# A change to a kernel

A Trainium2 kernel in raw Bass. Each change is traced through the code before it is run; then its result is given, and at the end why.

## The inputs

From the reference program:

~~~python
D_MODEL = 1024
BATCH = 1
SEQ = 1024
DEPTH = 2
SSM_HEADS = 16
SSM_HEAD_DIM = 64
SSM_INNER = SSM_HEADS * SSM_HEAD_DIM
SSM_GROUPS = 2
SSM_STATE = 128
SSM_CONV = 5
SSM_CHUNK = 128
SSM_XBC = SSM_INNER + 2 * SSM_GROUPS * SSM_STATE
POOL_WIDTH = D_MODEL
POOL_WINDOWS = (2, 4, 8, 16)
POOL_GROUP = POOL_WIDTH // len(POOL_WINDOWS)
EVEN_IN = SSM_INNER + SSM_XBC + 2 * SSM_HEADS + POOL_WIDTH
EVEN_MIX = SSM_INNER + POOL_WIDTH
ATT_HEADS = 8
ATT_HEAD_DIM = 64
ATT_BLOCK = 128
REL_BUCKETS = 32
REL_MAX_DIST = 128
FF = 2816
FF_CONV = 3
EPS = 1e-6
N_EVEN = (DEPTH + 1) // 2
N_ODD = DEPTH // 2
kernel_name = 'hybrid_ssd_pool_diffattn_encoder'
~~~

The reference program's inputs, by name, type and shape:

~~~text
x: float32 [1, 1024, 1024]
c: float32 [1, 1024]
norm_g: float32 [2, 4, 1024]
w_ada: float32 [2, 1024, 6144]
b_ada: float32 [2, 6144]
e_w_in: float32 [1, 1024, 3616]
e_conv_w: float32 [1, 5, 1536]
e_conv_b: float32 [1, 1536]
e_dt_bias: float32 [1, 2, 16]
e_a_log: float32 [1, 2, 16]
e_d_skip: float32 [1, 16]
e_ssm_norm: float32 [1, 1024]
e_pool_w: float32 [1, 4, 256, 256]
e_pool_scale: float32 [1, 1024]
e_w_out: float32 [1, 2048, 1024]
o_w_qkv: float32 [1, 1024, 3072]
o_lam_q1: float32 [1, 64]
o_lam_k1: float32 [1, 64]
o_lam_q2: float32 [1, 64]
o_lam_k2: float32 [1, 64]
o_subln: float32 [1, 128]
o_w_o: float32 [1, 1024, 1024]
rel_table: float32 [32, 8]
f_w_up: float32 [2, 1024, 5632]
f_conv_w: float32 [2, 3, 2816]
f_conv_b: float32 [2, 2816]
f_w_down: float32 [2, 2816, 1024]
~~~

## The kernel

This version passes the check below. Parts that the changes do not touch are left out, as marked.

~~~python
from contextlib import ExitStack
import numpy as np
import concourse.bass as bass
from concourse import mybir
P = 128
SEQ = 1024
D = 1024
KT = D // P
CH = SEQ // P
HALF = 512
SSM_HEADS, SSM_HEAD_DIM, SSM_GROUPS, SSM_STATE = 16, 64, 2, 128
HPG = SSM_HEADS // SSM_GROUPS
# ... lines 13 to 15 left out
FF = 2816
EPS = 1e-6
LAM_INIT = 0.8 - 0.6 * float(np.exp(-0.3))
MASKED = -float(2 ** 100)
STRIP = 2048 - P
F32 = mybir.dt.float32
F32R = mybir.dt.float32r
ALU = mybir.AluOpType
ACT = mybir.ActivationFunctionType
ds = bass.ds
P_BADA, P_C, P_SSMN, P_PSC, P_SUBLN = 0, 96, 104, 112, 120
P_NG, P_CW = 0, 64
P_FCW, P_FCB, P_CB = 0, 66, 110
U_DT, U_U, U_XS, U_Z = 0, 1, 9, 21
# ... lines 30 to 38 stand in the diff
        base = (nc.sbuf_base + 31) // 32 * 32
        KB = 1024
        def at(name, kb, shape, dt=F32):
            return nc.alloc_sbuf_tensor_at(name, shape, dt, offset=base + int(kb * KB))
        def sem(name):
            return ctx.enter_context(nc.semaphore(name))
        X = at("x_res", 0, [P, KT, SEQ])
        Hh = at("h_hi", 32, [P, KT, SEQ], F32R)
        Hl = at("h_lo", 64, [P, KT, SEQ], F32R)
        w_raw = at("w_raw", 96, [P, 2, 1024])
        w_hi = at("w_hi", 104, [P, 2, 1024], F32R)
        w_lo = at("w_lo", 112, [P, 2, 1024], F32R)
        AR = 120
        sq_sum = at("square_sum", AR + 36.25, [P, SEQ])
# ... lines 53 to 61 left out
        ada_w0 = at("ada_w_first", 32, [P, ADA_START // 2, 8, 512])
        CPW = 1028
        cp = at("conv_in", AR + 64, [P, 2, CPW])
        ca = at("conv_acc", AR + 72.25, [P, 2, SEQ])
        UPW = 1040
        up = at("pool_in", AR, [P, 2, UPW])
        ta = at("pool_a", AR + 8.25, [P, 2, UPW])
        tb = at("pool_b", AR + 16.5, [P, 2, UPW])
        pg = at("pool_g", AR + 25, [P, 2, SEQ])
        pool_w = at("pool_w", AR + 33, [P, 8, 256])
        edge = at("pool_edge", AR + 41, [P, 4, 16])
        dt_row = at("dt_rows", AR + 42, [P, SEQ])
        MS = AR + 82
        ident = at("ident", MS, [P, P])
        ones = at("ones", MS + 0.5, [P, P])
        par = at("params", MS + 1, [P, 4, P])
        mods = at("mods", MS + 3, [P, 96])
        coef = at("coef", MS + 3.375, [P, 8, 8])
        cs_c = at("silu_c", MS + 3.625, [P, 8])
        std = at("std", MS + 3.6875, [P, 8])
        rs = at("rstd", MS + 3.75, [P, 8])
        eps = at("eps", MS + 3.8125, [P, 8])
        lamv = at("lam_v", MS + 3.875, [P, 8])
# ... lines 85 to 90 stand in the diff
            return nc.dram_tensor(name, shape, F32, kind="Internal").ap()
        z_dram = scratch("z_scratch", [KT, P, SEQ])
        yp_dram = scratch("yp_scratch", [KT, P, SEQ])
        acc_dram = scratch("acc_scratch", [KT, P, SEQ])
        o_dram = scratch("o_scratch", [ATT_HEADS, P, SEQ])
        dt_dram = scratch("dt_scratch", [32, SEQ])
        f_dram = scratch("bias_scratch", [ATT_HEADS, 2048])
        skew_dram = scratch("skew_scratch", [ATT_HEADS, P, STRIP])
        s_phase = sem("phase_done")
        s_loaded = [sem("w_loaded0"), sem("w_loaded1")]
        s_hi, s_lo, s_used = sem("w_hi_done"), sem("w_lo_done"), sem("w_used")
        s_par, s_xin = sem("params_loaded"), [sem("x_loaded0"), sem("x_loaded1")]
        s_atl, s_lam, s_f, s_fc, s_fs, s_strip = (sem("att_tables_loaded"), sem("lambda_steps"), sem("bias_rows_done"),
                                                  sem("bias_rows_copied"), sem("bias_saved"), sem("strip_loaded"))
        s_lexp = sem("lambda_exp")
        s_ident = sem("pool_constants_done")
# ... lines 107 to 111 left out
        s_adaL, s_mods = [sem("ada_loaded0"), sem("ada_loaded1")], sem("mods_done")
        s_adaP, s_adaV, s_apc, s_avc = (sem("ada_batch_pool"), sem("ada_batch_dve"), sem("ada_step_pool"),
                                        sem("ada_step_dve"))
        s_red = sem("ada_part_summed")
# ... lines 116 to 125 left out
        s_yps = [sem("yp_saved0"), sem("yp_saved1")]
        s_dts = sem("dt_saved")
# ... lines 128 to 147 left out
        def gemm_tile(pe, u0, ps, nk=KT, cw=P, m=0, rh=None, rl=None, k_wait=None, ks=None):
            s = u0 % 2
            for k in ks or range(nk):
# ... lines 151 to 154 left out
                for n in range(2):
                    o, c = ps[:, n * HALF:(n + 1) * HALF], slice(n * HALF, (n + 1) * HALF)
                    pe.matmul(o, wh, rh[:, k, c], start=(k == 0), stop=False)
                    pe.matmul(o, wh, rl[:, k, c], start=False, stop=False)
                for n in range(2):
                    o, c = ps[:, n * HALF:(n + 1) * HALF], slice(n * HALF, (n + 1) * HALF)
# ... lines 161 to 178 left out
        def o_square_dve(dve, e, k):
# ... lines 180 to 182 left out
            dve.tensor_tensor(sq_sum[:], sq_sum[:], sq[:, k % 2], ALU.add).then_inc(s_addV, 1)
# ... lines 184 to 187 left out
        def add_squares(eng, e, dst, src, added):
            eng.wait_ge(s_sq, KT * e + max(dst, src) + 1)
            eng.tensor_tensor(O[:, dst], O[:, dst], O[:, src], ALU.add).then_inc(added, 1)
        def sums_pe(pe, tile, first=True, last=True):
            for c in range(CH):
                mm = pe.matmul(pM[:, 1, c:c + 1], tile[:, c * P:(c + 1) * P], ones[:, 0:1],
                               start=(first and c == 0), stop=last, skip_group_check=True)
            if last:
                mm.then_inc(s_squ, 1)
        def rows_slot(e):
            return int(e == 5)
        def rows_pe(pe, e):
            pe.wait_ge(s_rs, e + 1)
            for c in range(CH):
                last = pe.matmul(pM[:, rows_slot(e), c * P:(c + 1) * P], rs[:, c:c + 1].to_broadcast([P, P]), ident[:],
                                 start=True, stop=True)
            last.then_inc(s_R, 1)
        def std_act(act, e):
            act.wait_ge(s_squ, e + 1)
            act.activation(std[:, 0:8], pM[:, 1, 0:8], ACT.Sqrt, bias=eps[:, 0:1], scale=1.0 / D).then_inc(s_std, 1)
# ... lines 208 to 210 left out
        def scale_dve(dve, e, src, a):
            dve.wait_ge(s_R, e + 1)
            for k in range(KT):
                dve.scalar_tensor_tensor(O[:, k], src[:, k], a(k), pM[:, rows_slot(e)], ALU.mult, ALU.mult).then_inc(s_t1, 1)
# ... lines 215 to 220 left out
        def residual(who, eng, e, g):
# ... lines 222 to 237 left out
            elif who == "dve":
                rstd_dve(eng, e)
                for k in scale_dve(eng, e, O, g):
                    if k not in RES_POOL:
                        eng.wait_ge(s_t1, KT * e + k + 1)
                        eng.tensor_tensor(X[:, k], X[:, k], O[:, k], ALU.add).then_inc(s_resV, 1)
# ... lines 244 to 250 left out
            else:
                for k in RES_POOL:
                    eng.wait_ge(s_t1, KT * e + k + 1)
                    eng.tensor_tensor(X[:, k], X[:, k], O[:, k], ALU.add).then_inc(s_resP, 1)
                    if k == 0 and not last:
                        add_squares(eng, e + 1, 0, 1, s_addP)
        def norm(who, eng, e, src, a, b, between=None):
            between = between or (lambda eng: None)
            n = splits[e]
            def lo(k, done):
# ... lines 261 to 263 left out
                if b and who == "dve":
                    i = eng.scalar_tensor_tensor(Hl[:, k], O[:, k], b(k), Hh[:, k].bitcast(F32), ALU.add, ALU.subtract)
# ... lines 266 to 308 left out
        def mod_of(layer, which):
            return lambda k: mods[:, layer * 48 + which * 8 + k:layer * 48 + which * 8 + k + 1]
        def ada_owner(b):
            if b in ADA_POOL:
                return s_adaP, ADA_POOL.index(b) + 1
            if b < ADA_START:
                return s_adaV, ADA_DVE.index(b) + 1
            return s_adaV, len(ADA_DVE) + b - ADA_START + 1
        def ada_src(eng, b):
            if b < ADA_START:
                eng.wait_ge(s_adaF[b // 2], 16)
                return ada_w0[:, b // 2, :, (b % 2) * 256:(b % 2) * 256 + 256]
            eng.wait_ge(s_adaL[b % 2], 16 * ((b - ADA_START) // 2 + 1))
            return ada_w[:, b % 2]
        def ada_dve(dve, b):
            w = ada_src(dve, b)
            n = 7 * (ada_owner(b)[1] - 1)
            for k in range(KT):
                c = cs_c[:, k:k + 1]
                if k:
                    dve.wait_ge(s_avc, n + k)
                if k == KT - 1 and b >= 2:
                    dve.wait_ge(s_red, b - 1)
                if k == 0:
                    dve.tensor_scalar(w[:, 0], w[:, 0], c, None, ALU.mult).then_inc(s_avc, 1)
                elif k < KT - 1:
                    dve.scalar_tensor_tensor(w[:, 0], w[:, k], c, w[:, 0], ALU.mult, ALU.add).then_inc(s_avc, 1)
                else:
                    dve.scalar_tensor_tensor(ada_r[b % 2][:], w[:, k], c, w[:, 0], ALU.mult, ALU.add).then_inc(s_adaV, 1)
        def ada_pool(pool, b):
            w = ada_src(pool, b)
            n = 3 * (ada_owner(b)[1] - 1)
            c = cs_c[:].rearrange("p (k o) -> p k o", o=1).to_broadcast([P, KT, 256])
            pool.tensor_tensor(w, w, c, ALU.mult).then_inc(s_apc, 1)
            pool.wait_ge(s_apc, n + 1)
            pool.tensor_tensor(w[:, 0:4], w[:, 0:4], w[:, 4:8], ALU.add).then_inc(s_apc, 1)
            pool.wait_ge(s_apc, n + 2)
            pool.tensor_tensor(w[:, 0:2], w[:, 0:2], w[:, 2:4], ALU.add).then_inc(s_apc, 1)
            pool.wait_ge(s_apc, n + 3)
            if b == ADA_POOL[0]:
                pool.wait_ge(s_addV, KT - 1)
            if b >= 2:
                pool.wait_ge(s_red, b - 1)
# ... lines 352 to 357 stand in the diff
            last.then_inc(s_red, 1)
        def ada_load(sp, b):
            if b >= ADA_START + 2:
                sp.wait_ge(*ada_owner(b - 2))
            l, c = divmod(b * 256, 6 * D)
            sp.dma_start(ada_w[:, b % 2], unit_src(io["w_ada"][l], 0, 8, c, 256)).then_inc(s_adaL[b % 2], 16)
        w_in = io["e_w_in"][0]
        w_out = io["e_w_out"][0]
        def pool_tile(j):
            return 2 * (3 - j // 2) + j % 2
        def in_cols(u):
            if u < U_U:
                return 1024 + SSM_XBC + 32 - P
            if u < U_XS:
                return 1024 + SSM_XBC + 32 + pool_tile(u - U_U) * P
            if u < U_Z:
                return 1024 + (u - U_XS) * P
            return (u - U_Z) * P
        def ada_of(u):
            if u < U_U:
                return []
            if u < U_XS:
                return [ADA_START + 2 * (u - U_U), ADA_START + 2 * (u - U_U) + 1]
# ... lines 381 to 387 stand in the diff
            def prow(tile, r0, ap):
                nonlocal n_par
                sp.dma_start(rows[r0:r0 + ap.shape[0], tile, :], ap).then_inc(s_par, 16)
                n_par += 1
            prow(0, P_BADA, io["b_ada"].rearrange("l (r c) -> (l r) c", c=P))
            prow(0, P_C, io["c"].rearrange("a (r c) -> (a r) c", c=P))
            prow(0, P_SSMN, io["e_ssm_norm"].rearrange("a (r c) -> (a r) c", c=P))
            prow(0, P_PSC, io["e_pool_scale"].rearrange("a (r c) -> (a r) c", c=P))
            prow(0, P_SUBLN, io["o_subln"])
            prow(1, P_NG, io["norm_g"].rearrange("l j (r c) -> (l j r) c", c=P))
            prow(1, P_CW, io["e_conv_w"][0].rearrange("j (r c) -> (j r) c", c=P))
            prow(2, P_FCW, io["f_conv_w"][0].rearrange("j (r c) -> (j r) c", c=P))
            prow(2, P_FCB, io["f_conv_b"].rearrange("l (r c) -> (l r) c", c=P))
# ... lines 401 to 407 left out
            for n in range(2):
                sp.dma_start(xin[:, :, n * HALF:(n + 1) * HALF],
                             io["x"][0].rearrange("(c p) d -> p c d", p=P)[:, :, n * HALF:(n + 1) * HALF]
                             ).then_inc(s_xin[n], 16)
            for n in range(ADA_START // 2):
# ... lines 413 to 424 left out
            for u in range(0, U_OUTB):
                if u + 3 < U_OUTB:
                    load_unit(sp, u + 3, 0, unit_src(w_in, 0, 8, in_cols(u + 3), P))
                elif u + 3 < U_OUTB + 2:
                    load_unit(sp, u + 3, 0, unit_src(w_out, 8, 8, (u + 3 - U_OUTB) * P, P))
                for b in ada_of(u + 1) if u + 1 < U_OUTB else ():
                    ada_load(sp, b)
            stream_rest(sp)
        def stream_rest(sp):
# ... lines 434 to 437 left out
            pairs(U_OUTB + 2, 6, lambda j: unit_src(w_out, 8, 8, (j + 2) * P, P))
# ... lines 439 to 462 left out
                    if j < 8:
                        src = unit_src(wu, 0, 8, (j % 2) * FF + (j // 2) * P + i * 512, P)
                    else:
                        src = unit_src(wd, i * 4, 4, (j - 8) * 256, 256)
                    sp.dma_start(w_raw[:, s, :].rearrange("p (k c) -> p k c", k=src.shape[1]), src
                                 ).then_inc(s_loaded[s], 16)
            for j in range(4):
                load_unit(sp, u0 + 60 + j, 0, unit_src(wu, 0, 8, (j % 2) * FF + (20 + j // 2) * P, P))
            for j in range(2):
                load_unit(sp, u0 + 64 + j, 0, unit_src(wd, 20, 2, j * 512, 512))
        def setup_pool(pool):
            pool.memset(ident[:], 0.0).then_inc(s_ident, 1)
            pool.memset(ones[:], 1.0).then_inc(s_ident, 1)
# ... lines 476 to 482 stand in the diff
            pool.dma_start(f_dram, frow[:]).then_inc(s_fs, 16)
            pool.wait_ge(s_cs, 1)
            for b in ADA_POOL:
                ada_pool(pool, b)
# ... lines 487 to 493 stand in the diff
            last.then_inc(s_parT, 1)
            pe.wait_ge(s_lam, 1)
            pe.matmul(pG[:, 0, 0:2], ones[0:64, :], lamv[0:64, 4:6], start=True, stop=True).then_inc(s_f, 1)
            pe.wait_ge(s_lexp, 1)
            pe.wait_ge(s_atl, 96)
            for n in range(4):
                pe.matmul(pG[0:8, n // 2, (n % 2) * HALF:(n % 2) * HALF + HALF], relt[:], onehot[:, n * HALF:(n + 1) * HALF],
                          start=True, stop=True).then_inc(s_f, 1)
            for j in range(KT):
                if j % 4 == 0:
                    pe.wait_ge(s_xin[j // 4], 16)
                if j < 2:
                    pe.wait_ge(s_fc, 2 * j + 2)
                else:
                    pe.wait_ge(s_xC, j - 1)
                for c in range(CH):
                    last = pe.transpose(pG[:, j % 2, c * P:(c + 1) * P], xin[:, c, j * P:(j + 1) * P], ident[:])
# ... lines 511 to 516 left out
        def setup_act(act):
            act.wait_ge(s_parC, 4)
            act.activation(cs_c[:], par[:, 0, P_C:P_C + 8], ACT.Silu).then_inc(s_cs, 1)
# ... lines 520 to 522 left out
        def setup_dve(dve):
            dve.wait_ge(s_parT, 1)
            for t in range(4):
                dve.tensor_copy(par[:, t, 0:PR[t]], pM[:, 0, t * P:t * P + PR[t]]).then_inc(s_parC, 1)
# ... lines 527 to 530 left out
            dve.scalar_tensor_tensor(nlam[:, 0:1], nlam[:, 2:3], -LAM_INIT, nlam[:, 1:2], ALU.add, ALU.subtract
                                     ).then_inc(s_lam, 1)
            dve.wait_ge(s_parC, 4)
            dve.tensor_scalar(nlam[:, 4:5], par[:, 0, P_SUBLN:P_SUBLN + 1], 1.0 - LAM_INIT, None, ALU.mult
                              ).then_inc(s_lam, 1)
            for n in range(4):
                dve.wait_ge(s_f, n + 2)
                dve.tensor_scalar(frow[:, n * HALF:(n + 1) * HALF], pG[0:8, n // 2, (n % 2) * HALF:(n % 2) * HALF + HALF],
# ... lines 539 to 546 left out
            ada_dve(dve, ADA_DVE[0])
        def ada_direct_pe(pe, b):
            w = ada_src(pe, b)
            for m in range(2):
                for k in range(KT):
                    last = pe.matmul(pM[:, 1, 512 + 2 * b + m:513 + 2 * b + m], w[:, k, m * P:(m + 1) * P], cs_c[:, k:k + 1],
                                     start=(k == 0), stop=(k == KT - 1), skip_group_check=True)
            last.then_inc(s_red, 1)
        def ada_first_pe(pe):
            for b in range(2, ADA_START):
                if b in ADA_PE:
                    ada_direct_pe(pe, b)
                else:
                    ada_pe(pe, b)
# ... lines 561 to 563 left out
        def first_mods_dve(dve):
            ada_dve(dve, ADA_DVE[1])
            for u in range(2):
                split_lo(dve, u)
            ada_dve(dve, ADA_DVE[2])
            dve.wait_ge(s_red, ADA_START)
            dve.wait_ge(s_parC, 4)
            dve.tensor_tensor(mods[:, 0:16], pM[:, 1, 512:528], par[:, 0, 0:16], ALU.add).then_inc(s_mods, 1)
            dve.wait_ge(s_mods, 1)
            scale_coef(dve, 0, 0)
            dve.wait_ge(s_small, 1)
        def scale_coef(dve, layer, half):
            m = mods[:, layer * 48 + half * 24 + 8:layer * 48 + half * 24 + 16]
            g = par[:, 1, P_NG + layer * 32 + half * 16:P_NG + layer * 32 + half * 16 + 8]
            dve.scalar_tensor_tensor(coef[:, layer * 4 + half * 2], m, 1.0, g, ALU.add, ALU.mult).then_inc(s_small, 1)
        def gate_coef(dve, layer, half):
            m = mods[:, layer * 48 + half * 24 + 16:layer * 48 + half * 24 + 24]
            g = par[:, 1, P_NG + layer * 32 + half * 16 + 8:P_NG + layer * 32 + half * 16 + 16]
            dve.tensor_tensor(coef[:, layer * 4 + half * 2 + 1], m, g, ALU.mult).then_inc(s_small, 1)
# ... lines 583 to 585 left out
        def inproj_pe(pe):
            def unit(u, hook=None):
                pe.wait_ge(s_lo, u + 1)
                ev_in_wait(pe, u)
                gemm_tile(pe, u, pG[:, u % 2], rh=Hh, rl=Hl, k_wait=hook).then_inc(s_used, 1)
            def pool_product(n):
                pe.wait_ge(s_pg, 2 * (n + 1))
                g = 3 - n
                for m in range(2):
                    for n in range(2):
                        q = 4 * (3 - g) + 2 * m + n
                        if q >= 3:
                            pe.wait_ge(s_ype, q - 2)
                        for k in range(2):
                            last = pe.matmul(pM[:, (q % 3) // 2, (q % 3) % 2 * HALF:(q % 3) % 2 * HALF + HALF],
# ... lines 601 to 624 stand in the diff
            act.activation(dt_row[96:128, :], pG[96:128, 0, :], ACT.Copy).then_inc(s_evin[0], 1)
            split_hi(act, 2)
# ... lines 627 to 635 stand in the diff
            for j in range(8):
                u = U_U + j
                act.wait_ge(s_used, u + 1)
                split_hi(act, u + 2)
                if j >= 2:
                    act.wait_ge(s_pg, j - 1)
                act.activation(up[:, j % 2, 8:8 + SEQ], pG[:, u % 2], ACT.Copy).then_inc(s_evin[u % 2], 1)
                if u >= 3 and u % 2 == 1:
                    for q in range(4):
                        yp_evac(4 * ((u - 3) // 2) + q)
            for q in range(4):
# ... lines 647 to 652 stand in the diff
                act.wait_ge(s_used, u + 1)
                split_hi(act, u + 2)
                act.activation(cp[:, s, 2:2 + SEQ], pG[:, u % 2], ACT.Copy).then_inc(s_evin[u % 2], 1)
                act.wait_ge(s_evin[u % 2], u // 2 + 1)
# ... lines 657 to 663 stand in the diff
                    silu(j - 1)
            for j in range(8):
                u = U_Z + j
                s = j % 2
                act.wait_ge(s_used, u + 1)
                split_hi(act, u + 2)
                if j == 0:
                    silu(11)
                if j >= 2:
                    act.wait_ge(s_zs[s], 16 * (j // 2))
                act.activation(cp[:, s, 0:SEQ], pG[:, u % 2], ACT.Silu).then_inc(s_evin[u % 2], 1)
        def inproj_dve(dve):
            for s in range(2):
                dve.memset(up[:, s, 0:8], 0.0).then_inc(s_init, 1)
                dve.memset(up[:, s, 8 + SEQ:UPW], 0.0).then_inc(s_init, 1)
                dve.memset(cp[:, s, 0:2], 0.0).then_inc(s_init, 1)
                dve.memset(cp[:, s, 2 + SEQ:CPW], 0.0).then_inc(s_init, 1)
            dve.wait_ge(s_init, 8)
            split_lo(dve, 2)
            dve.wait_ge(s_pconst, 32)
            e = 0
            adds = 0
            for j in range(8):
                u, s, g = U_U + j, j % 2, 3 - j // 2
# ... lines 688 to 694 stand in the diff
                dve.tensor_tensor(w[:, s, SEQ:SEQ + 8], w[:, s, SEQ:SEQ + 8], edge[:, g, 8:16], ALU.mult
                                  ).then_inc(s_edge, 1)
                e += 2
                dve.wait_ge(s_edge, e)
                if j >= 2:
# ... lines 700 to 705 stand in the diff
                dve.wait_ge(s_tap, j + 1)
                for k in range(1, 5):
                    if k > 1:
                        dve.wait_ge(s_cch, 3 * j + k - 1)
                    dve.scalar_tensor_tensor(ca[:, s], cp[:, s, k:k + SEQ], par[:, 1, P_CW + k * 12 + j:P_CW + k * 12 + j + 1],
                                             ca[:, s], ALU.mult, ALU.add).then_inc(s_cch if k < 4 else s_conv, 1)
                for b in ada_of(u):
                    ada_dve(dve, b)
            for j in range(8):
                split_lo(dve, U_Z + j + 2)
# ... lines 716 to 728 stand in the diff
            pool.dma_start(dt_dram, dt_row[96:128, :]).then_inc(s_dts, 16)
            adds = 0
            for j in range(8):
                u, s, g = U_U + j, j % 2, 3 - j // 2
                pool.wait_ge(s_evin[u % 2], u // 2 + 1)
                if j >= 2:
                    pool.wait_ge(s_pg, j - 1)
                for lv, (src, dst, off, lo, hi) in enumerate(((up, ta, None, 1, 1040), (ta, tb, 1, 2, 1039),
                                                              (tb, ta, 2, 4, 1037), (ta, tb, 4, 8, 1032))[:g + 1]):
                    l, r = (lo - 1, lo) if off is None else (lo - off, lo + off)
                    n = hi - lo
                    if lv:
                        pool.wait_ge(s_win, adds)
                    pool.tensor_tensor(dst[:, s, lo:hi], src[:, s, l:l + n], src[:, s, r:r + n], ALU.add
                                       ).then_inc(s_win, 1)
                    adds += 1
                if u >= 3 and u % 2 == 1:
                    yp_save(pool, (u - 3) // 2)
            yp_save(pool, 3)
            for j in range(8):
                u = U_Z + j
                pool.wait_ge(s_evin[u % 2], u // 2 + 1)
# ... lines 751 to 762 stand in the diff
            for part, (k0, k1) in enumerate(((0, LOAD_A), (LOAD_A, n))):
                pool.dma_start(dst[:, k0:k1], dram[k0:k1].rearrange("k p s -> p k s")).then_inc(s_ypl[part], 16)
        s_oh, s_ol = sem("split_hi_done"), sem("split_lo_done")
        s_evb, s_accs = sem("outb_evacuated"), [sem("acc_saved0"), sem("acc_saved1")]
        def split_O_act(act, n):
            for k in range(KT):
                if k in (0, LOAD_A):
                    act.wait_ge(s_ypl[k > 0], 16 * (n + 1))
                act.activation(Hh[:, k], O[:, k], ACT.Copy).then_inc(s_oh, 1)
        def split_O_dve(dve, n):
            for k in range(KT):
                dve.wait_ge(s_oh, KT * n + k + 1)
                dve.tensor_tensor(Hl[:, k], O[:, k], Hh[:, k].bitcast(F32), ALU.subtract).then_inc(s_ol, 1)
        def gemm8_pe(pe, u0, ev, k_wait=None):
            def body(i, s):
                pe.wait_ge(s_lo, u0 + s + 1 + 2 * i)
                gemm_tile(pe, u0 + s, pG[:, s], rh=Hh, rl=Hl, k_wait=k_wait if i is first else None
                          ).then_inc(s_used, 1)
            first = 0
            body(first, 0)
            body(first, 1)
            with pe.Fori(1, 4) as i:
                for s in range(2):
                    pe.wait_ge(ev, s - 1 + 2 * i)
# ... lines 787 to 792 stand in the diff
            for j in range(8):
                act.wait_ge(s_used, U_OUTB + j + 1)
                if j >= 2:
                    act.wait_ge(s_accs[j % 2], 16 * (j // 2))
                act.activation(O[:, j % 2], pG[:, j % 2], ACT.Copy).then_inc(s_evb, 1)
                split_hi(act, U_OUTB + j + 2)
        def outb_dve(dve):
# ... lines 800 to 805 stand in the diff
                pool.wait_ge(s_evb, j + 1)
                pool.dma_start(acc_dram[j], O[:, j % 2]).then_inc(s_accs[j % 2], 16)
            for s in range(2):
                pool.wait_ge(s_accs[s], 64)
        xS = at("x_S", 32, [P, CH, 1024])
        yS = at("y_S", 64, [P, CH, 1024])
        BS = at("B_S", AR + 48, [P, CH, 256])
        Gm = at("G_scores", AR + 56, [P, 2, SEQ])
        tri = at("tri", AR + 64, [P, 2, P])
        mask = at("mask", AR + 65, [P, 2, P])
        maskR = at("mask_r", AR + 66, [P, 2, P], F32R)
        identR = at("ident_r", AR + 67, [P, P], F32R)
        T2 = at("cs_rows", AR + 68, [64, SEQ], F32R)
# ... lines 819 to 858 left out
        def ssd1_pool(pool):
# ... lines 860 to 883 left out
            pool.tensor_copy(identR[:], ident[:]).then_inc(s_sc, 1)
# ... lines 885 to 887 left out
        def ssd1_pe(pe):
            for c in range(CH):
# ... lines 890 to 892 left out
                for j in range(KT):
                    last = pe.transpose(pG[:, s, j * P:(j + 1) * P], xbc[:, j, c * P:(c + 1) * P], ident[:])
                last.then_inc(s_xst[s], 1)
                if c == 3:
                    pe.wait_ge(s_sdl, 64)
                    for cc in range(CH):
                        last = pe.transpose(pM[:, 0, cc * 32:(cc + 1) * 32], dtT[:, cc * P:(cc + 1) * P],
                                            ident[0:32, 0:32])
                    last.then_inc(s_bt, 1)
            pe.wait_ge(s_sp, 1)
            for c in range(CH):
                for g in range(2):
                    o = (c % 4) * 256 + g * P
                    last = pe.transpose(pM[:, c // 4, o:o + P], xbc[:, 8 + g, c * P:(c + 1) * P], ident[:])
# ... lines 907 to 915 left out
            for g in range(2):
                for c in range(CH):
                    cc = slice(c * P, (c + 1) * P)
                    last = pe.matmul(pM[:, g, cc], xbc[:, 8 + g, cc], xbc[:, 10 + g, cc], start=True, stop=True)
                last.then_inc(s_bt, 1)
            pe.wait_ge(s_csc, 2)
            for c in range(CH):
                last = pe.transpose(pG[0:32, 1, c * P:(c + 1) * P], csS[:, c], ident[:])
            last.then_inc(s_cs2, 1)
        def ssd1_act(act):
# ... lines 926 to 936 left out
            for g in range(2):
                act.wait_ge(s_bt, g + 3)
                act.activation(Gm[:, g], pM[:, g], ACT.Copy)
            act.wait_ge(s_cs2, 2)
            act.activation(T2[0:32, :], pG[0:32, 1], ACT.Copy).then_inc(s_T2h, 1)
        def ssd1_dve(dve):
# ... lines 943 to 950 left out
            then(dve.tensor_tensor(v3, pM[:, 0, 0:256].rearrange("p (c h) -> p c h", c=CH),
                                   dtb[:].rearrange("p (o h) -> p o h", o=1).to_broadcast([P, CH, 32]), ALU.add))
            then(dve.scalar_tensor_tensor(ax, v, -1.0, v, ALU.mult, ALU.max))
            dve.wait_ge(s_spe, 1)
            then(dve.tensor_scalar(d, e, 2.0, None, ALU.add))
# ... lines 956 to 959 left out
            for k in (13, 11, 9, 7, 5, 3):
                then(dve.scalar_tensor_tensor(p, p, 1.0 / k, z2, ALU.add, ALU.mult))
            then(dve.scalar_tensor_tensor(p, p, 1.0, z, ALU.add, ALU.mult))
            then(dve.tensor_scalar(r, v, 0.0, None, ALU.max))
            then(dve.scalar_tensor_tensor(dtS[:].rearrange("p c h -> p (c h)"), p, 2.0, r, ALU.mult, ALU.add))
# ... lines 965 to 969 left out
            for h in range(2):
                dve.tensor_copy(BS[:, 4 * h:4 * h + 4].rearrange("p c n -> p (c n)"), pM[:, h]).then_inc(s_bc, 1)
# ... lines 972 to 989 left out
        def diag_pe(pe):
            def y_of(h):
# ... lines 992 to 994 left out
                ps = pM[:, (h % 4) // 2, (h % 2) * HALF:(h % 2) * HALF + HALF]
# ... lines 996 to 999 left out
            for h in range(SSM_HEADS):
                for d in range(2):
# ... lines 1002 to 1004 left out
                    for n in range(2):
                        pe.matmul(pG[:, d, n * HALF:(n + 1) * HALF], selR[:, hd:hd + 1].to_broadcast([64, P]),
                                  T2[:, n * HALF:(n + 1) * HALF], start=True, stop=False)
                    for n in range(2):
                        o = pG[:, d, n * HALF:(n + 1) * HALF]
# ... lines 1010 to 1038 left out
        def diag_dve(dve):
            def evac(h):
                dve.wait_ge(s_y, h + 1)
                ps = pM[:, (h % 4) // 2, (h % 2) * HALF:(h % 2) * HALF + HALF].rearrange("p (c q) -> p c q", c=CH)
                dve.scalar_tensor_tensor(yS[:, :, h * 64:(h + 1) * 64], xS[:, :, h * 64:(h + 1) * 64],
                                         dskip[:, h:h + 1], ps, ALU.mult, ALU.add).then_inc(s_yev, 1)
            for h in range(SSM_HEADS):
# ... lines 1046 to 1052 left out
                dve.tensor_tensor(E_[:, h % 2, 1], E_[:, h % 2, 1], E_[:, h % 2, 0], ALU.add).then_inc(s_sum, 1)
# ... lines 1054 to 1063 left out
        def off_pe(pe):
            for t in range(CH):
                for d in range(2):
                    c = t if d == 0 else CH - 1 - t
                    if t >= 1:
# ... lines 1069 to 1071 left out
                        for g in range(2):
                            last = pe.matmul(pM[:, d, g * HALF:(g + 1) * HALF], xbc[:, 10 + g, c * P:(c + 1) * P],
                                             st[:, d, g * HALF:(g + 1) * HALF], start=True, stop=True)
                        last.then_inc(s_off[d], 1)
                    if t < CH - 1:
                        pe.wait_ge(s_xw[d], t + 1)
                        for g in range(2):
                            last = pe.matmul(pG[:, d, g * HALF:(g + 1) * HALF], BS[:, c, g * P:(g + 1) * P],
                                             xw[:, d, g * HALF:(g + 1) * HALF], start=True, stop=True)
                        last.then_inc(s_Sp[d], 1)
        def off_pool(pool):
            n = [0]
            def acc(t, d):
# ... lines 1085 to 1088 left out
                pool.tensor_tensor(yS[:, c], yS[:, c], tmp[:, d], ALU.add).then_inc(s_yacc, 1)
# ... lines 1090 to 1101 left out
        def off_dve(dve):
            for t in range(CH):
                for d in range(2):
                    c = t if d == 0 else CH - 1 - t
                    if t >= 1:
# ... lines 1107 to 1109 left out
                        dve.tensor_tensor(as_heads(tmp[:, d]), as_heads(pM[:, d]), heads_of(offE, c, d), ALU.mult
                                          ).then_inc(s_tmp[d], 1)
                    if 1 <= t < CH - 1:
# ... lines 1113 to 1117 left out
                        dve.tensor_tensor(st[:, d], st[:, d], pG[:, d], ALU.add).then_inc(s_st[d], 1)
# ... lines 1119 to 1125 left out
        def gate_pe(pe):
            for j in range(KT):
                if j >= 2:
                    pe.wait_ge(s_yz, j - 1)
                for c in range(CH):
                    last = pe.transpose(pG[:, j % 2, c * P:(c + 1) * P], yS[:, c, j * P:(j + 1) * P], ident[:])
# ... lines 1132 to 1152 left out
        def outa_dve(dve):
            dve.wait_ge(s_acl, 16)
            for j in range(8):
                dve.wait_ge(s_used, U_OUTA + j + 1)
                dve.tensor_tensor(O[:, j], pG[:, j % 2], acc_in[:, j], ALU.add).then_inc(s_eva, 1)
# ... lines 1158 to 1169 left out
        def ffn_pe(pe, L, u0):
# ... lines 1171 to 1179 left out
            def down(j, uu, i, nk, cw, base_t):
                nm = cw // P
                pe.wait_ge(s_lo, uu + 1 + 12 * i)
                for m in range(nm):
# ... lines 1184 to 1186 left out
                    last = gemm_tile(pe, uu, pM[:, t % 2], nk, cw, m, act_h, act_l, kw)
# ... lines 1188 to 1228 left out
        def ffn_dve(dve, L, u0):
# ... lines 1230 to 1234 left out
            def up(t, slot, uu, i):
                n = 22 * L + t
                cw = par[:, 2 + L, :]
# ... lines 1238 to 1240 left out
                dve.tensor_scalar(gc[:], gp[:, 0:SEQ], cw[:, ds(P_FCW + t + 4 * i, 1)],
                                  par[:, 2, ds(P_FCB + n + 4 * i, 1)], ALU.mult, ALU.add).then_inc(s_fch, 1)
                dve.wait_ge(s_fch, 2 * n + 1 + 8 * i)
                dve.scalar_tensor_tensor(gc[:], gp[:, 1:1 + SEQ], cw[:, ds(P_FCW + 22 + t + 4 * i, 1)], gc[:],
                                         ALU.mult, ALU.add).then_inc(s_fch, 1)
                dve.wait_ge(s_fch, 2 * n + 2 + 8 * i)
                dve.scalar_tensor_tensor(gc[:], gp[:, 2:2 + SEQ], cw[:, ds(P_FCW + 44 + t + 4 * i, 1)], gc[:],
                                         ALU.mult, ALU.add).then_inc(s_fconv, 1)
# ... lines 1249 to 1255 left out
            def down(j, uu, i, cw, base_t, base_dn, squares=False):
                nm = cw // P
                for m in range(nm):
# ... lines 1259 to 1264 left out
                    dve.tensor_tensor(O[:, t], O[:, t], pM[:, t % 2], ALU.add).then_inc(s_dev[t % 2], 1)
# ... lines 1266 to 1328 left out
        def bank(h, j, n):
            if h:
                return pG[:, 0, HALF:2 * HALF]
            return (pM[:, 0], pG[:, 0], pG[:, 1])[j][:, n * HALF:(n + 1) * HALF]
# ... lines 1333 to 1337 left out
        def att_pe(pe):
            last_T = [None]
            def mms(h, j, n, i0, i1):
                s = (U_ATT + 3 * h + j) % 2
                ps = bank(h, j, n)
                c = slice(n * HALF, (n + 1) * HALF)
                for i in range(i0, i1):
                    k, x = i // 3, i % 3
                    w = (w_hi, w_hi, w_lo)[x][:, s, k * P:(k + 1) * P]
                    mm = pe.matmul(ps, w, (Hh, Hl, Hh)[x][:, k, c], start=(i == 0), stop=(i == 23))
                if i1 == 24:
                    mm.then_inc(s_half if n == 0 else s_used, 1)
# ... lines 1350 to 1365 left out
            def scores(g):
# ... lines 1367 to 1371 left out
                for n in range(2):
                    for x, (q, k) in enumerate(((qh, kh), (ql, kh), (qh, kl))):
                        for m in range(2):
                            r = slice(64 * m, 64 * m + 64)
                            mm = pe.matmul(pM[:, m, n * HALF:(n + 1) * HALF], q[r, b * P:(b + 1) * P],
                                           k[r, n * HALF:(n + 1) * HALF], start=(x == 0), stop=(x == 2))
                            if n == 1 and x == 2:
                                mm.then_inc(s_qk, 1)
            def step(src, done, reader, value):
                if last_T[0]:
                    pe.wait_ge(*last_T[0])
                for c in range(CH):
                    mm = pe.transpose(pG[:, 1, c * P:(c + 1) * P], src(c), ident[:])
                mm.then_inc(done, 1)
                last_T[0] = (reader, value)
            def av(g):
# ... lines 1388 to 1393 left out
                for c in range(CH):
                    pe.matmul(o, aT[:, i, 0, c], v_hl[:, h % 2, c], start=(c == 0), stop=False, skip_group_check=True)
                    mm = pe.matmul(o[:, 0:P], aT[:, i, 1, c], v_hl[:, h % 2, c, 0], start=False, stop=(c == CH - 1),
                                   skip_group_check=True)
                mm.then_inc(s_av, 1)
# ... lines 1399 to 1435 left out
        def att_act(act):
            def kq_hi(h, j, n):
                group_done(act, h, j, n)
                c = slice(n * HALF, (n + 1) * HALF)
                act.activation(qk[h % 2][(2, 0)[j]][:, c], bank(h, j, n), ACT.Copy, scale=(1.0, -ATT_DH ** -0.5)[j]
                               ).then_inc(s_kqh, 1)
            def v_copy(h, n):
# ... lines 1443 to 1447 left out
                act.activation(v_t[:, n * HALF:(n + 1) * HALF], bank(h, 2, n), ACT.Copy).then_inc(s_vt, 1)
# ... lines 1449 to 1528 left out
        def att_dve(dve):
            def kq_lo(h, j, n):
                c = slice(n * HALF, (n + 1) * HALF)
# ... lines 1532 to 1535 left out
            def add_bias(g):
                h, b = g // CH, g % CH
                for m in range(2):
# ... lines 1539 to 1546 left out
                    dve.tensor_tensor_reduce(out=t, in0=pM[:, m],
                                             in1=strip[h % 2][:, (CH - 1 - b) * P:(CH - 1 - b) * P + SEQ], scale=1.0,
                                             scalar=3.0e38, op0=ALU.add, op1=ALU.min, accum_out=mn[:, g % 8, m:m + 1]
                                             ).then_inc(s_add, 1)
            def combine(g):
# ... lines 1552 to 1558 left out
                dve.scalar_tensor_tensor(E0[:, g % 3], E1[:, g % 2], ratio[:, s8, 0:1], E0[:, g % 3], ALU.mult, ALU.add
# ... lines 1560 to 1564 left out
            def o_sum(g):
# ... lines 1566 to 1569 left out
                dve.scalar_tensor_tensor(o_t[:, h % 2, b], pG[:, 0, 256 * i:256 * i + P], inv[:, g % 8, 0:1], o_p[:, i],
                                         ALU.mult, ALU.add).then_inc(s_on, 1)
# ... lines 1572 to 1640 left out
        LAST = ATT_HEADS - 1
        def wo_pe(pe):
            pe.wait_ge(s_add, 2 * NB)
            def unit(j, ks):
                if ks[0] == 0:
                    pe.wait_ge(s_lo, U_WO + j + 1)
                    if j >= 2:
                        pe.wait_ge(s_evo, j - 1)
                return gemm_tile(pe, U_WO + j, pM[:, j % 2], rh=Hh, rl=Hl, ks=ks,
                                 k_wait=(lambda k: pe.wait_ge(s_ol, KT + k + 1)) if j == 0 else None)
            unit(0, range(0, LAST))
            pe.wait_ge(s_of, ATT_HEADS)
            pe.wait_ge(s_aTl, NB)
            for c in range(CH):
                mm = pe.transpose(pG[:, 1, c * P:(c + 1) * P], o_t[:, LAST % 2, c], ident[:])
            mm.then_inc(s_oT, 1)
            unit(0, range(LAST, KT)).then_inc(s_used, 1)
            for j in range(1, 8):
                unit(j, range(KT)).then_inc(s_used, 1)
# ... lines 1660 to 1667 left out
        def wo_dve(dve):
# ... lines 1669 to 1671 left out
            for j in range(8):
                dve.wait_ge(s_used, U_WO + j + 1)
                dve.tensor_copy(O[:, j], pM[:, j % 2]).then_inc(s_evo, 1)
# ... lines 1675 to 1679 left out
        def out_pe(pe):
            for j in range(KT):
# ... lines 1682 to 1684 left out
                for c in range(CH):
                    last = pe.transpose(pG[:, j % 2, c * P:(c + 1) * P], X[:, j, c * P:(c + 1) * P], ident[:])
# ... lines 1687 to 1698 left out
        def program(who, e):
# ... lines 1700 to 1717 left out
            norm(who, e, 1, O, lambda k: par[:, 0, P_SSMN + k:P_SSMN + k + 1], None)
# ... lines 1719 to 1785 left out
~~~

## The check

Each version is built for the chip and then run in the instruction-level simulator with its race detector on. The run must end, and the outputs must be finite and agree with the reference within bounds. A version can fail by a data race, a semaphore race, a deadlock, NaN or inf, wrong values, a read of memory that it has not written, or a refusal by the build. The simulator fills memory that was never written with NaN and refuses most reads of bytes that still belong to an earlier tile. The race detector takes semaphore waits and drains, with what follows from them, as order. Queue order serves between TensorE's matmuls and transposes, except in the row-tile case below; on another engine it does not order a compute instruction's write after an earlier compute instruction's read, whatever the distance. It also counts as data races, when nothing orders them, two engines on one PSUM bank and 32-partition quadrant, reads included; two matmuls from different row tiles of one tiling mode into one bank and quadrant; and two Pool instructions in which different Q7 cores both read or both write the same 16 partitions, the cores being counted from each operand's start partition. A wait on an engine's compute instruction covers its earlier compute instructions. Most reads of SBUF or PSUM bytes last written under another tensor's name are refused, padding included.

## Change 1, to the kernel above

~~~diff
--- before.py
+++ after.py
@@ -30,9 +30,9 @@
 U_OUTB, U_OUTA = 29, 37
 U_FFN0, U_ATT, U_WO, U_FFN1 = 45, 111, 135, 143
 U_END = 209
-ADA_START, ADA_XS, ADA_Z, ADA_END = 8, 24, 32, 48
+ADA_START, ADA_XS, ADA_Z, ADA_END = 8, 24, 34, 48
 ADA_PE, ADA_POOL, ADA_DVE = (0, 1, 4), (2, 6), (3, 5, 7)
-ADA_IN_XS = (1, 1, 0, 1, 1, 0, 1, 1, 0, 1, 1, 0)
+ADA_IN_XS = (1, 1, 1, 1, 1, 0, 1, 1, 1, 1, 1, 0)
 def build(nc, io, out):
     ctx = ExitStack()
     with ctx:
@@ -85,6 +85,8 @@
         credit = at("credit", MS + 4, [P, 8])
         ada_r = [at("ada_part0", AR + 80.25, [P, 256]), at("ada_part1", MS + 4.25, [P, 256])]
         nlam = at("neg_lam", MS + 3.9375, [P, 8])
+        NR = ADA_END - ADA_START
+        pick = at("pick_row", MS + 5.25, [P, 2 * NR - 1])
         pG = ctx.enter_context(nc.psum_tensor("psum_gemm", [P, 2, 1024], F32))
         pM = ctx.enter_context(nc.psum_tensor("psum_misc", [P, 2, 1024], F32))
         def scratch(name, shape):
@@ -352,6 +354,11 @@
             pool.tensor_tensor(ada_r[b % 2][:], w[:, 0], w[:, 1], ALU.add).then_inc(s_adaP, 1)
         def ada_pe(pe, b):
             pe.wait_ge(*ada_owner(b))
+            if b >= ADA_START:
+                r = b - ADA_START
+                pe.matmul(pM[0:NR, 1, 512:768], pick[:, NR - 1 - r:2 * NR - 1 - r], ada_r[b % 2][:], start=(r == 0),
+                          stop=(r == NR - 1), skip_group_check=True).then_inc(s_red, 1)
+                return
             for m in range(2):
                 last = pe.matmul(pM[:, 1, 512 + 2 * b + m:513 + 2 * b + m], ada_r[b % 2][:, m * P:(m + 1) * P],
                                  ones[:, 0:1], start=True, stop=True)
@@ -381,7 +388,7 @@
             if u < U_Z:
                 b = ADA_XS + sum(ADA_IN_XS[:u - U_XS])
                 return list(range(b, b + ADA_IN_XS[u - U_XS]))
-            return [ADA_Z + 2 * (u - U_Z), ADA_Z + 2 * (u - U_Z) + 1]
+            return [ADA_Z + 2 * (u - U_Z), ADA_Z + 2 * (u - U_Z) + 1] if u < U_OUTB - 1 else []
         block = ctx.enter_context(nc.Block())
         def sp_program(sp):
             n_par = 0
@@ -476,7 +483,9 @@
             pool.memset(eps[:], EPS).then_inc(s_ident, 1)
             for n, first in enumerate((s_gev, s_vev, s_dev[0], s_dev[1])):
                 pool.memset(credit[:, n:n + 1], 0.0).then_inc(first, 1)
-            pool.wait_ge(s_ident, 1)
+            pool.memset(pick[:], 0.0).then_inc(s_ident, 1)
+            pool.wait_ge(s_ident, 4)
+            pool.memset(pick[:, NR - 1:NR], 1.0).then_inc(s_ident, 1)
             pool.affine_select(out=ident[:], in_=ident[:], compare_op=ALU.not_equal, fill=1.0, base=0,
                                pattern=[[-1, P]], channel_multiplier=1).then_inc(s_ident, 1)
             pool.wait_ge(s_fc, 4)
@@ -487,7 +496,7 @@
             pool.wait_ge(s_small, 1)
         PR = (121, 124, 122, 66)
         def setup_pe(pe):
-            pe.wait_ge(s_ident, 4)
+            pe.wait_ge(s_ident, 6)
             pe.wait_ge(s_par, 16 * 11)
             for t in range(4):
                 last = pe.transpose(pM[:, 0, t * P:t * P + PR[t]], rows[0:PR[t], t, :], ident[0:PR[t], 0:PR[t]])
@@ -601,24 +610,28 @@
                                              pool_w[:, 2 * g + k, m * P:(m + 1) * P],
                                              pg[:, k, n * HALF:(n + 1) * HALF], start=(k == 0), stop=(k == 1))
                         last.then_inc(s_ypm, 1)
-            def sums_of(u):
+            def hook_of(u):
                 def hook(k):
                     if k == 4:
-                        for b in ada_of(u):
+                        for b in ada_of(u - 2)[U_XS <= u - 2 < U_Z and 0 or 1:]:
+                            ada_pe(pe, b)
+                    if k == 5 and u == U_XS:
+                        pool_product(3)
+                    if k == 7 and not U_XS <= u - 1 < U_Z:
+                        for b in ada_of(u - 1)[:1]:
                             ada_pe(pe, b)
                 return hook
             pe.wait_ge(s_fc, 4)
             unit(0, hook=normed(pe, 0))
             for u in range(1, U_XS):
-                unit(u, hook=sums_of(u - 1))
+                unit(u, hook=hook_of(u))
                 if u == 3:
                     pe.wait_ge(s_pconst, 32)
                 if u >= 3 and u % 2 == 1:
                     pool_product((u - 3) // 2)
-            pool_product(3)
             for u in range(U_XS, U_OUTB):
-                unit(u, hook=sums_of(u - 1))
-            for b in ada_of(U_OUTB - 1):
+                unit(u, hook=hook_of(u))
+            for b in ada_of(U_OUTB - 2)[1:]:
                 ada_pe(pe, b)
         def inproj_act(act):
             act.wait_ge(s_used, 1)
@@ -627,9 +640,10 @@
             def yp_evac(q):
                 g, m, n = 3 - q // 4, (q // 2) % 2, q % 2
                 act.wait_ge(s_ypm, q + 1)
-                if q >= 4 and n == 0:
+                t = (ca, tb)[q >= 12]
+                if 4 <= q < 12 and n == 0:
                     act.wait_ge(s_yps[m], 16 * (q // 4))
-                act.activation(ca[:, m, n * HALF:(n + 1) * HALF],
+                act.activation(t[:, m, n * HALF:(n + 1) * HALF],
                                pM[:, (q % 3) // 2, (q % 3) % 2 * HALF:(q % 3) % 2 * HALF + HALF], ACT.Copy,
                                scale=par[:, 0, P_PSC + 2 * g + m:P_PSC + 2 * g + m + 1]).then_inc(s_ype, 1)
             act.wait_ge(s_init, 4)
@@ -647,6 +661,8 @@
                 yp_evac(12 + q)
             def silu(j):
                 act.wait_ge(s_conv, j + 1)
+                if j == 4:
+                    act.wait_ge(s_dts, 48)
                 act.activation(xbc[:, j], ca[:, j % 2], ACT.Silu).then_inc(s_silu, 1)
             for j in range(12):
                 u, s = U_XS + j, j % 2
@@ -657,7 +673,7 @@
                 if j >= 2:
                     act.wait_ge(s_silu, j - 1)
                 else:
-                    act.wait_ge(s_yps[s], 64)
+                    act.wait_ge(s_yps[s], 48)
                 act.activation(ca[:, s], cp[:, s, 0:SEQ], ACT.Identity, bias=par[:, 2, P_CB + j:P_CB + j + 1],
                                scale=par[:, 1, P_CW + j:P_CW + j + 1]).then_inc(s_tap, 1)
                 if j:
@@ -688,7 +704,7 @@
                 adds += g + 1
                 w = (ta, tb)[g % 2]
                 split_lo(dve, u + 2)
-                for b in ada_of(u):
+                for b in ada_of(u)[:1 if j >= 4 else 2]:
                     ada_dve(dve, b)
                 dve.wait_ge(s_win, adds)
                 dve.tensor_tensor(w[:, s, 8:16], w[:, s, 8:16], edge[:, g, 0:8], ALU.mult).then_inc(s_edge, 1)
@@ -700,6 +716,8 @@
                     dve.wait_ge(s_ypm, 4 * (j // 2))
                 dve.scalar_tensor_tensor(pg[:, s], w[:, s, 8:8 + SEQ], 1.0 / POOL_WINDOWS[g],
                                          up[:, s, 8:8 + SEQ], ALU.mult, ALU.subtract).then_inc(s_pg, 1)
+                for b in ada_of(u)[1 if j >= 4 else 2:]:
+                    ada_dve(dve, b)
             for j in range(12):
                 u, s = U_XS + j, j % 2
                 split_lo(dve, u + 2)
@@ -716,13 +734,7 @@
                 for b in ada_of(U_Z + j):
                     ada_dve(dve, b)
             dve.wait_ge(s_red, ADA_END)
-            dve.tensor_tensor(mods[:, 16:96], pM[:, 1, 528:608], par[:, 0, 16:96], ALU.add).then_inc(s_mods, 1)
-            dve.wait_ge(s_mods, 2)
-            for l in range(2):
-                for h in range(2):
-                    if (l, h) != (0, 0):
-                        scale_coef(dve, l, h)
-                    gate_coef(dve, l, h)
+            dve.tensor_copy(ada_r[1][0:NR, :], pM[0:NR, 1, 512:768]).then_inc(s_mods, 1)
         def inproj_pool(pool):
             pool.wait_ge(s_init, 8)
             pool.wait_ge(s_evin[0], 1)
@@ -751,12 +763,12 @@
                 pool.dma_start(z_dram[j], cp[:, j % 2, 0:SEQ]).then_inc(s_zs[j % 2], 16)
             for s in range(2):
                 pool.wait_ge(s_zs[s], 64)
-                pool.wait_ge(s_yps[s], 64)
-            pool.wait_ge(s_dts, 16)
+                pool.wait_ge(s_yps[s], 48)
+            pool.wait_ge(s_dts, 48)
         def yp_save(pool, n):
             for m in range(2):
                 pool.wait_ge(s_ype, 4 * n + 2 * m + 2)
-                pool.dma_start(yp_dram[2 * (3 - n) + m], ca[:, m]).then_inc(s_yps[m], 16)
+                pool.dma_start(yp_dram[2 * (3 - n) + m], (ca, tb)[n == 3][:, m, 0:SEQ]).then_inc(s_dts if n == 3 else s_yps[m], 16)
         s_ypl = [sem("o_loaded_first"), sem("o_loaded_rest")]
         LOAD_A = 3
         def load_tiles(pool, dst, dram, n=KT):
@@ -787,6 +799,10 @@
                     body(i, s)
         def outb_pe(pe):
             gemm8_pe(pe, U_OUTB, s_evb, lambda k: pe.wait_ge(s_ol, k + 1))
+            pe.wait_ge(s_mods, 2)
+            for m in range(2):
+                mm = pe.transpose(pM[:, 0, m * NR:(m + 1) * NR], ada_r[1][0:NR, m * P:(m + 1) * P], ident[0:NR, 0:NR])
+            mm.then_inc(s_red, 1)
         def outb_act(act):
             split_O_act(act, 0)
             act.wait_ge(s_ol, KT)
@@ -800,6 +816,16 @@
             split_O_dve(dve, 0)
             for j in range(8):
                 split_lo(dve, U_OUTB + j + 2)
+            dve.wait_ge(s_red, ADA_END + 1)
+            for m in range(2):
+                dve.tensor_tensor(mods[:, 16:96].rearrange("p (r m) -> p r m", m=2)[:, :, m], pM[:, 0, m * NR:(m + 1) * NR],
+                                  par[:, 0, 16:96].rearrange("p (r m) -> p r m", m=2)[:, :, m], ALU.add).then_inc(s_mods, 1)
+            dve.wait_ge(s_mods, 4)
+            for l in range(2):
+                for h in range(2):
+                    if (l, h) != (0, 0):
+                        scale_coef(dve, l, h)
+                    gate_coef(dve, l, h)
         def outb_pool(pool):
             load_tiles(pool, O, yp_dram)
             for j in range(8):
~~~

### Trace

1. The diff, hunk by hunk.
 - Constants: `ADA_Z` 32→34, and `ADA_IN_XS` now has ten ones.
 - `NR` = 40, and new tile `pick` [P,79] at MS+5.25.
 - `ada_pe`: for b >= 8, one matmul into `pM[0:40,1,512:768]`.
 - `ada_of`: nothing for u = 28.
 - `setup_pool` and `setup_pe`: `pick` memsets, `s_ident` up to 6.
 - `inproj_pe`: `sums_of` becomes `hook_of`, and `pool_product(3)` moves into a hook.
 - `yp_evac` and `yp_save`: last group through `tb`, counted on `s_dts` (48).
 - `silu(4)` gains a wait, and the tap waits go 64→48.
 - `inproj_dve`: `ada_dve` calls are split around the pool product. The end of the phase becomes a copy to `ada_r[1]`.
 - `outb_pe` and `outb_dve`: two transposes, then the mods and coefficients.

2. Batch numbering. The ones in `(1, 1, 1, 1, 1, 0, 1, 1, 1, 1, 1, 0)` total 10, and 24 + 10 = 34 = `ADA_Z`. For u = 21..27 the batches are 34..47, and u = 28 gives none. All of 8..47 are named once, so 40 = `NR`. That closes.

3. Space. `ada_r[1]` is 1024 bytes at MS+4.25 and ends at MS+5.25, where `pick` starts. 120+82+5.25 = 207.25 KiB = 212224 bytes. With 316 more it is 212540, against 208 KiB = 212992. That leaves about 450 bytes, less what `base` takes beyond the 16 KiB DMA scratch, which is not printed. It fits if that excess is well within the margin.

4. `pick`. Increments before the new wait are ident 1, ones 2, eps 3, pick 4. `pool.wait_ge(s_ident, 4)` therefore orders the zero memset before the `pick[:, 39:40]` memset. That is 5 and the affine_select is 6, and `pe.wait_ge(s_ident, 6)` covers both. This closes.

5. The matmul. For r the slice is `pick[:, 39 - r:79 - r]`, 40 columns, with its one at local column r, so output row r receives the partition sum of `ada_r`. The ends r = 0 (39:79) and r = 39 (0:40) stay inside 79. The output is bank 3 of `pM`, quadrants 0 and 1. `start` at r = 0 clears the bits, and later matmuls add zero to other rows. The Trainium skill's PSUM page states that a start matmul clears them only in its own bank and the quadrants it writes. `pool_product` uses q % 3 → banks 0, 1, 2. Does r = 0 overwrite the sums for `mods[:, 0:16]` too early? `ada_owner(8)` is `s_adaV` 4, from DVE's `ada_dve(8)`, which comes after `first_mods_dve` read them. Closed.

6. PE order of batches, pool part. `hook_of(u)` at k = 7 takes the first batch of u-1, and at k = 4 the rest of u-2.
 - Unit 2 k 7: batch 8. Unit 3 k 4: 9. Unit 3 k 7: 10. Unit 4 k 4: 11.
 - DVE at u = 2 runs `ada_dve(10)`, needing `s_red` 9 (batch 8 done), and `ada_dve(11)`, needing 10 (batch 9, unit 3 k 4). Unit 3's low part was split at DVE u = 1, so no cycle forms.
 - Middle, u = 5: DVE's 16 needs `s_red` 15 (batch 14, unit 5 k 7). After `s_pg`, 17 needs 16 (batch 15, unit 6 k 4). `pool_product(1)` after unit 5 waits for `s_pg` 4, which DVE gives at u = 4 after batch 15, and that needs only 13, at unit 5 k 4.
 - Last, u = 8: 22 needs 21 (batch 20, unit 8 k 7). `s_pg` 8 follows, letting `pool_product(3)` at unit 9 k 5 go. 23 needs 22 (batch 21, unit 9 k 4). Unit 9 k 7 sums 22.
 This part is ordered and live.

7. PE order of batches, XS part. The k = 4 line is `ada_of(u - 2)[U_XS <= u - 2 < U_Z and 0 or 1:]`. What does the start index evaluate to inside XS? The chained comparison is True, `True and 0` is 0, and `0 or 1` is 1. Outside XS, `False or 1` is 1. The index is 1 in every case.
 - Unit 10: `ada_of(8)[1:]` = [23], and `s_red` becomes 24. At k = 7, u-1 = 9 lies in XS, so nothing is taken.
 - Unit 11: `ada_of(9)` = [24], and `[24][1:]` is empty. At k = 7, u-1 = 10 is excluded.
 - Unit 12: `ada_of(10)` = [25], sliced to empty.
 - Through unit 21 at k = 7 (u-1 = 20, still in XS) nothing is taken. Batches 24..33 each stand alone in their unit, so none gets an `ada_pe` call.
 - The first later call is unit 22 k 7, with `ada_of(21)[:1]` = [34].
 Is there another caller for them? After the loop only `ada_of(U_OUTB - 2)[1:]` = [47] is called. There is none.

8. The consequence on DVE. In XS, `for b in ada_of(u): ada_dve(dve, b)` runs each batch.
 - j = 0: b = 24, last step waits for `s_red` 23, met.
 - j = 1: b = 25 waits for 24, met at unit 10.
 - j = 2: b = 26 waits `dve.wait_ge(s_red, b - 1)` = 25.
 `s_red` stands at 24. The next increment belongs to batch 34, at unit 22, after `pe.wait_ge(*ada_owner(34))`, an `s_adaV` value DVE can reach only after passing batch 26. PE is stopped sooner: units need `pe.wait_ge(s_lo, u + 1)`, and DVE at u = 11 has split only up to u + 2 = 13. Unit 14 waits for `s_lo` 15 and never gets it. ACT then waits for `s_conv`. The hang is certain on every schedule.

9. `tb` for the last pool group. Its last readers are the j = 5 windows (g = 1). `yp_evac(12)` waits for `s_ypm` 13, which follows `s_pg` 8, and so all of them. Columns 0:1024 of 1040 are written, and `[:, m, 0:SEQ]` is saved. Tile `xbc[4]`, where the arena appears to be reused, is guarded by `s_dts` 48, all three saves at full count. Nothing fails here before the hang.

10. The dropped waits for `s_yps` 64. `ca` carries q < 12 only, so three saves per slot, 48, cover it. `pool_product(3)` reads `pg` and `pool_w`. Its evacuations come before ACT's XS loop, and the product is issued inside unit 9, before ACT needs `s_used` 10. No cycle.

11. End of phase. `dve.wait_ge(s_red, ADA_END)` = 48 would get only 38 increments anyway. The transposes in `outb_pe` take [40,128] into [128,40] at `pM[:,0,0:80]`, with `ident[0:40,0:40]`. Column m*40+r against parameter 16+2r+m agrees with 128-column blocks of a 256-wide batch. That code is sound but never reached.

12. Weighing. The space margin is thin but shows no overflow. The pool-phase ordering holds. The slice index that is always 1 leaves out ten sums, so DVE should stop at batch 26 waiting for `s_red` 25. The forecast is a deadlock.

Verdict before the run: it deadlocks (chance of passing: 2 in 100).

### Result

The version deadlocked.

~~~text
DeadlockException: Deadlock detected!
simulate(): machine quiescent with 18 timeline(s) still parked — deadlock:
  core 0 I-10475: parked on SemWait { wait: SyncWait { sync_type: semaphore, id: 162, ant_name: Some("conv_done"), wait_mode: sem_ge_imm, wait_value: Some(4), wait_reg: None }, receive_overhead_ns: 8 }
  core 0 I-13258: parked on SemWait { wait: SyncWait { sync_type: semaphore, id: 134, ant_name: Some("ada_part_summed"), wait_mode: sem_ge_imm, wait_value: Some(25), wait_reg: None }, receive_overhead_ns: 7 }
[cut]
~~~

## Trying a fix

Steps 7 and 8 found it. `ada_part_summed` at 25 is DVE's `s_red` wait in batch 26; `conv_done` at 4 is ACT's `silu(3)`, starved behind it. The `and 0 or 1` index must yield 0 inside XS, so batches 24..33 are summed in order.

~~~diff
--- before.py
+++ after.py
@@ -614,5 +614,5 @@
                 def hook(k):
                     if k == 4:
-                        for b in ada_of(u - 2)[U_XS <= u - 2 < U_Z and 0 or 1:]:
+                        for b in ada_of(u - 2)[0 if U_XS <= u - 2 < U_Z else 1:]:
                             ada_pe(pe, b)
                     if k == 5 and u == U_XS:
~~~

Units 11 to 21 now sum 24..33 at k = 4, after 23 in unit 10 and before 34 in unit 22, so `s_red` reaches 48. Batch 26 needs only 24's sum, in unit 11, whose low part was split at u = 9. No cycle appears. The risk is a hidden race on `pM` bank 0 between the late `mods` reads in `outb_dve` and the next phase, whose waits are partly left out. Chance of passing: 77 in 100.

The patched version passed the check.

The pass confirms that moving the slice start to 0 inside XS clears the deadlock; the patched version was not run on a chip. The patch cures the fault: it adds the ten missing sums, gives up no part of the change, and needs no second place mended. The forecast's worry over `pM` bank 0 rested on left-out waits, and the checker reported no race there. No run tested the change's other hunks alone.

## Why change 1 failed

The deciding rule is Python's evaluation of `and` and `or`: a falsy 0 in the middle always falls through to the last operand. The rest is the semaphore count, and both are in the code. Before the change `sums_of(u - 1)` summed all of `ada_of(u - 1)` with no slice, so a lone batch could not be missed. A chip would hang too, since the increments are absent from the program; not run.

The trace in hindsight. The forecast was right, and by the real cause. Step 7 decided it by evaluating the index in both cases, and step 8 followed it to the DVE wait that the message shows and to ACT stopping on `s_conv`. Step 3 rested on the unprinted value of `base`, and step 9 on the unprinted place of `xbc`. The failing version reached simulation and the patched version, with the same allocations, passed, which settles the space doubt. The checker's pass also agrees with what steps 9 to 11 held of `tb`, the 48 counts and the closing transposes. The trace named no second fault, and the run showed none.

To carry over. When code picks a value by `cond and a or b`, as here with `and 0 or 1`, evaluate both branches: a falsy `a`, such as 0, is never chosen over a truthy `b`. Then check that every batch index still gets exactly one call that increments the semaphore later batches wait on.
